# PSUM pool re-dealt by phase, with convolution, chunk-input and gate intermediates moved to PSUM and the dt projection rebuilt on float32r

A Trainium2 kernel in Tile, reviewed for correctness before it was run.

## The reference

~~~python
import math
import jax, jax.numpy as jnp
from jax import lax
import numpy as np
D_MODEL = 1024
BATCH = 1
SEQ = 1024
DEPTH = 1
DEC_BATCH = 8
DEC_SEQ = 8
PAST_LEN = 8192
PAGE_SIZE = 128
D_INNER = D_MODEL
HEAD_DIM = 64
N_HEADS = D_INNER // HEAD_DIM
N_GROUPS = 2
HEADS_PER_GROUP = N_HEADS // N_GROUPS
D_STATE = 128
CONV_WIDTH = 4
CONV_DIM = D_INNER + 2 * N_GROUPS * D_STATE
SSD_CHUNK = 128
D_POOL = D_MODEL // 2
POOL_WINDOWS = (2, 4, 8, 16)
N_POOL_GROUPS = len(POOL_WINDOWS)
POOL_GROUP = D_POOL // N_POOL_GROUPS
POOL_HIST = max(POOL_WINDOWS) - 1
N_BRANCHES = 2
EPS = 1e-6
IN_SPLITS = (D_INNER, CONV_DIM, N_HEADS, D_POOL, D_POOL, N_BRANCHES * D_MODEL)
D_IN_PROJ = sum(IN_SPLITS)
IN_OFFSETS = tuple(int(v) for v in np.cumsum(IN_SPLITS)[:-1])
kernel_name = 'hybrid_ssd_pool_gated_decoder_step'
F32 = jnp.float32
def _rmsnorm(x, g):
    xf = x.astype(F32)
    xf = xf * lax.rsqrt(jnp.mean(xf * xf, axis=-1, keepdims=True) + EPS)
    return (xf * g.astype(F32)).astype(x.dtype)
def _causal_conv(xbc, buf, conv_w, conv_b):
    L = xbc.shape[1]
    ext = jnp.concatenate([buf.astype(xbc.dtype), xbc], axis=1)
    extf = ext.astype(F32)
    w = conv_w.astype(F32)
    out = conv_b.astype(F32)
    for k in range(CONV_WIDTH):
        out = out + extf[:, k:k + L] * w[k]
    return jax.nn.silu(out), ext[:, -(CONV_WIDTH - 1):]
def _ssd(x, dt, a, b_in, c_in, h0):
    bsz, l = x.shape[0], x.shape[1]
    q = math.gcd(l, SSD_CHUNK)
    nc = l // q
    xr = (x * dt[..., None]).reshape(bsz, nc, q, N_GROUPS, HEADS_PER_GROUP, HEAD_DIM)
    adt = (dt * a).reshape(bsz, nc, q, N_GROUPS, HEADS_PER_GROUP)
    acum = jnp.cumsum(adt, axis=2)
    bc = b_in.reshape(bsz, nc, q, N_GROUPS, D_STATE)
    cc = c_in.reshape(bsz, nc, q, N_GROUPS, D_STATE)
    causal = jnp.tril(jnp.ones((q, q), dtype=bool))[None, None, :, :, None, None]
    seg = acum[:, :, :, None] - acum[:, :, None, :]
    decay = jnp.exp(jnp.where(causal, seg, -jnp.inf))
    cb = jnp.einsum('bclgn,bcsgn->bclsg', cc, bc)
    y_diag = jnp.einsum('bclsg,bclsgr,bcsgrp->bclgrp', cb, decay, xr)
    decay_to_end = jnp.exp(acum[:, :, -1:] - acum)
    chunk_states = jnp.einsum('bcsgn,bcsgr,bcsgrp->bcgrpn', bc, decay_to_end, xr)
    chunk_decay = jnp.exp(acum[:, :, -1])
    def step(h, inp):
        st, dec = inp
        return h * dec[..., None, None] + st, h
    h0r = h0.reshape(bsz, N_GROUPS, HEADS_PER_GROUP, HEAD_DIM, D_STATE)
    h_final, h_in = lax.scan(step, h0r, (jnp.moveaxis(chunk_states, 1, 0), jnp.moveaxis(chunk_decay, 1, 0)))
    h_in = jnp.moveaxis(h_in, 0, 1)
    y_off = jnp.einsum('bclgn,bcgrpn,bclgr->bclgrp', cc, h_in, jnp.exp(acum))
    y = (y_diag + y_off).reshape(bsz, l, N_HEADS, HEAD_DIM)
    return y, h_final.reshape(bsz, N_HEADS, HEAD_DIM, D_STATE)
def _mamba_branch(z, xbc, dt_raw, conv_buf, ssm_state, conv_w, conv_b, dt_bias, a_log, d_skip, ssm_norm):
    bsz, L, _ = z.shape
    xbc_act, new_conv = _causal_conv(xbc, conv_buf, conv_w, conv_b)
    xs = xbc_act[..., :D_INNER].reshape(bsz, L, N_HEADS, HEAD_DIM)
    bm = xbc_act[..., D_INNER:D_INNER + N_GROUPS * D_STATE].reshape(bsz, L, N_GROUPS, D_STATE)
    cm = xbc_act[..., D_INNER + N_GROUPS * D_STATE:].reshape(bsz, L, N_GROUPS, D_STATE)
    dt = jax.nn.softplus(dt_raw.astype(F32) + dt_bias.astype(F32))
    a = -jnp.exp(a_log.astype(F32))
    y, new_ssm = _ssd(xs, dt, a, bm, cm, ssm_state.astype(F32))
    y = y + d_skip.astype(F32)[:, None] * xs
    y = y.reshape(bsz, L, D_INNER) * jax.nn.silu(z.astype(F32))
    yg = y.reshape(bsz, L, N_GROUPS, D_INNER // N_GROUPS)
    yg = yg * lax.rsqrt(jnp.mean(yg * yg, axis=-1, keepdims=True) + EPS)
    y = yg.reshape(bsz, L, D_INNER) * ssm_norm.astype(F32)
    return y, new_conv, new_ssm
def _pool_branch(u, g, buf, pos0, pool_mix, pool_scale):
    bsz, L, _ = u.shape
    ext = jnp.concatenate([buf.astype(u.dtype), u], axis=1)
    extf = ext.astype(F32)
    csum = jnp.concatenate([jnp.zeros((bsz, 1, D_POOL), F32), jnp.cumsum(extf, axis=1)], axis=1)
    hi = csum[:, POOL_HIST + 1:]
    pos = jnp.arange(L, dtype=jnp.int32) + pos0
    means = []
    for k, w in enumerate(POOL_WINDOWS):
        sl = slice(k * POOL_GROUP, (k + 1) * POOL_GROUP)
        lo = csum[:, POOL_HIST + 1 - w:POOL_HIST + 1 - w + L, sl]
        cnt = jnp.minimum(pos + 1, w).astype(F32)
        means.append((hi[..., sl] - lo) / cnt[None, :, None])
    tok = extf[:, POOL_HIST:].reshape(bsz, L, N_POOL_GROUPS, POOL_GROUP)
    pooled = jnp.stack(means, axis=2) - tok
    mixed = jnp.einsum('blkc,kcd->blkd', pooled, pool_mix.astype(F32)).reshape(bsz, L, D_POOL)
    out = mixed * pool_scale.astype(F32) * jax.nn.silu(g.astype(F32))
    return out, ext[:, -POOL_HIST:]
def _layer(x, conv_buf, ssm_state, pool_buf, pos0, norm_pre, w_in, conv_w, conv_b, dt_bias, a_log,
           d_skip, ssm_norm, w_branch_a, pool_mix, pool_scale, w_branch_b, w_out, norm_post):
    h = _rmsnorm(x, norm_pre)
    proj = jnp.einsum('bld,de->ble', h, w_in)
    z, xbc, dt_raw, u, g, gates = jnp.split(proj, IN_OFFSETS, axis=-1)
    ya, new_conv, new_ssm = _mamba_branch(z, xbc, dt_raw, conv_buf, ssm_state, conv_w, conv_b,
                                          dt_bias, a_log, d_skip, ssm_norm)
    yb, new_pool = _pool_branch(u, g, pool_buf, pos0, pool_mix, pool_scale)
    pa = jnp.einsum('ble,ed->bld', ya.astype(x.dtype), w_branch_a)
    pb = jnp.einsum('ble,ed->bld', yb.astype(x.dtype), w_branch_b)
    gate_a, gate_b = jnp.split(gates, N_BRANCHES, axis=-1)
    merged = jax.nn.sigmoid(gate_a) * pa + jax.nn.sigmoid(gate_b) * pb
    out = jnp.einsum('bld,de->ble', merged, w_out)
    y = x + _rmsnorm(out, norm_post)
    return y, new_conv, new_ssm.astype(x.dtype), new_pool
def setup_inputs(seed: int = 0) -> dict:
    key = jax.random.key(seed)
    ks = jax.random.split(key, 24)
    nrm = lambda k, shp, s: s * jax.random.normal(k, shp, F32)
    dt0 = jnp.exp(jax.random.uniform(ks[9], (DEPTH, N_HEADS), F32, math.log(1e-3), math.log(1e-1)))
    return {
        'x_prompt': nrm(ks[0], (BATCH, SEQ, D_MODEL), 1.0),
        'x_sample': nrm(ks[1], (DEC_BATCH, DEC_SEQ, D_MODEL), 1.0),
        'state_conv': nrm(ks[2], (DEPTH, DEC_BATCH, CONV_WIDTH - 1, CONV_DIM), 1.0),
        'state_ssm': nrm(ks[3], (DEPTH, DEC_BATCH, N_HEADS, HEAD_DIM, D_STATE), 0.1),
        'state_pool': nrm(ks[4], (DEPTH, DEC_BATCH, POOL_HIST, D_POOL), 1.0),
        'norm_pre': 1.0 + nrm(ks[5], (DEPTH, D_MODEL), 0.02),
        'w_in': nrm(ks[6], (DEPTH, D_MODEL, D_IN_PROJ), D_MODEL ** -0.5),
        'conv_w': nrm(ks[7], (DEPTH, CONV_WIDTH, CONV_DIM), CONV_WIDTH ** -0.5),
        'conv_b': nrm(ks[8], (DEPTH, CONV_DIM), 0.02),
        'dt_bias': dt0 + jnp.log(-jnp.expm1(-dt0)),
        'a_log': jnp.log(jax.random.uniform(ks[10], (DEPTH, N_HEADS), F32, 1.0, 16.0)),
        'd_skip': 1.0 + nrm(ks[11], (DEPTH, N_HEADS), 0.02),
        'ssm_norm': 1.0 + nrm(ks[12], (DEPTH, D_INNER), 0.02),
        'w_branch_a': nrm(ks[13], (DEPTH, D_INNER, D_MODEL), D_INNER ** -0.5),
        'pool_mix': nrm(ks[14], (DEPTH, N_POOL_GROUPS, POOL_GROUP, POOL_GROUP), POOL_GROUP ** -0.5),
        'pool_scale': 1.0 + nrm(ks[15], (DEPTH, D_POOL), 0.02),
        'w_branch_b': nrm(ks[16], (DEPTH, D_POOL, D_MODEL), D_POOL ** -0.5),
        'w_out': nrm(ks[17], (DEPTH, D_MODEL, D_MODEL), D_MODEL ** -0.5),
        'norm_post': 1.0 + nrm(ks[18], (DEPTH, D_MODEL), 0.02),
    }
def reference(x_prompt, x_sample, state_conv, state_ssm, state_pool, norm_pre, w_in, conv_w, conv_b,
              dt_bias, a_log, d_skip, ssm_norm, w_branch_a, pool_mix, pool_scale, w_branch_b, w_out,
              norm_post):
    yp, ys = x_prompt, x_sample
    conv_p, ssm_p, pool_p, conv_s, ssm_s, pool_s = [], [], [], [], [], []
    for i in range(DEPTH):
        params = (norm_pre[i], w_in[i], conv_w[i], conv_b[i], dt_bias[i], a_log[i], d_skip[i], ssm_norm[i],
                  w_branch_a[i], pool_mix[i], pool_scale[i], w_branch_b[i], w_out[i], norm_post[i])
        dt_ = x_prompt.dtype
        zc = jnp.zeros((BATCH, CONV_WIDTH - 1, CONV_DIM), dt_)
        zs = jnp.zeros((BATCH, N_HEADS, HEAD_DIM, D_STATE), dt_)
        zq = jnp.zeros((BATCH, POOL_HIST, D_POOL), dt_)
        yp, c1, s1, q1 = _layer(yp, zc, zs, zq, 0, *params)
        ys, c2, s2, q2 = _layer(ys, state_conv[i], state_ssm[i], state_pool[i], PAST_LEN, *params)
        conv_p.append(c1); ssm_p.append(s1); pool_p.append(q1)
        conv_s.append(c2); ssm_s.append(s2); pool_s.append(q2)
    return (yp, ys, jnp.stack(conv_p), jnp.stack(ssm_p), jnp.stack(pool_p),
            jnp.stack(conv_s), jnp.stack(ssm_s), jnp.stack(pool_s))
_first_inputs = setup_inputs
def setup_inputs(seed=0):
    import zlib
    import numpy as np
    out = dict(_first_inputs(seed))
    spreads = {}
    factors = {}
    for name, (base, spread) in spreads.items():
        noise = np.random.default_rng([zlib.crc32(name.encode()), seed]).standard_normal(out[name].shape)
        drawn = base * np.exp(spread * noise) if base else spread * noise
        out[name] = __import__('jax').numpy.asarray(drawn.astype(out[name].dtype))
    for name, factor in factors.items():
        out[name] = (out[name] * factor).astype(out[name].dtype)
    return out
_narrow_inputs = setup_inputs
def setup_inputs(seed=0):
    out = dict(_narrow_inputs(seed))
    wider = {'d_skip': 5.84, 'ssm_norm': 5.3, 'pool_scale': 9.86, 'norm_post': 4.62}
    for name, times in wider.items():
        mean = out[name].mean()
        out[name] = (mean + times * (out[name] - mean)).astype(out[name].dtype)
    return out
_drawn_inputs = setup_inputs
def setup_inputs(seed=0):
    import zlib
    import numpy as np
    out = dict(_drawn_inputs(seed))
    spreads = {}
    factors = {}
    for name, (base, spread) in spreads.items():
        noise = np.random.default_rng([zlib.crc32(name.encode()), seed]).standard_normal(out[name].shape)
        drawn = base * np.exp(spread * noise) if base else spread * noise
        out[name] = __import__('jax').numpy.asarray(drawn.astype(out[name].dtype))
    for name, factor in factors.items():
        out[name] = (out[name] * factor).astype(out[name].dtype)
    return out
~~~

## The kernel before

This version passed the check below.

Parts that the change does not touch are left out, as marked.

~~~python
from collections import defaultdict
from contextlib import ExitStack
import concourse.bass as bass
import concourse.tile as tile
from concourse import mybir
from concourse._compat import with_exitstack
from concourse.masks import make_identity
F32 = mybir.dt.float32
F32R = mybir.dt.float32r
I32 = mybir.dt.int32
AF = mybir.ActivationFunctionType
ALU = mybir.AluOpType
D_MODEL = 1024
KD = 8
LP = 1024
DB, DS = 8, 8
NS = DB * DS
LT = LP + NS
CHUNKS = ((0, 256), (256, 640), (640, LT))
CTILES = ((0, 1), (2, 3, 4), (5, 6, 7, 8))
EPS = 1e-6
C_Z, C_X, C_B, C_C, C_DT, C_U, C_G, C_GA, C_GB = 0, 1024, 2048, 2304, 2560, 2576, 3088, 3600, 4624
WINDOWS = (2, 4, 8, 16)
HIST = 15
ZP = 13
ZQ = 8
class Slots:
    def __init__(self, pool, tag, n):
        self.pool, self.tag, self.free = pool, tag, n
@with_exitstack
# ... lines 31 to 36 left out
):
    nc = tc.nc
    ctx.enter_context(tc.manual_schedule())
    cst = ctx.enter_context(tc.tile_pool(name="cst", bufs=1))
    sm = ctx.enter_context(tc.tile_pool(name="sm", bufs=6))
    zp = ctx.enter_context(tc.tile_pool(name="zp", bufs=ZP))
    rp = ctx.enter_context(tc.tile_pool(name="rp", bufs=6))
    wp = ctx.enter_context(tc.tile_pool(name="wp", bufs=2))
    dp = ctx.enter_context(tc.tile_pool(name="dp", bufs=1, space=bass.MemoryType.DRAM))
    px = ctx.enter_context(tc.tile_pool(name="px", bufs=2, space=bass.MemoryType.PSUM))
    uid = [0]
    def nm(s):
        uid[0] += 1
        return f"{s}_{uid[0]}"
    big = [Slots(zp, "z", ZP)]
    owner = {}
    def zt(shape=(128, LT), dt=F32):
        for s in big:
            if s.free:
                s.free -= 1
                t = s.pool.tile(list(shape), dt, tag=s.tag, name=nm(s.tag))
                owner[id(t)] = (s, t)
                return t
        raise AssertionError("no slot is free")
    def zfree(*ts):
        for t in ts:
            owner.pop(id(t))[0].free += 1
    def rt(n=384):
        return rp.tile([128, 512], F32, tag="r", name=nm("r"))[:, 0:n]
    def mt(shape, dt=F32):
        return sm.tile(shape, dt, tag="m", name=nm("m"))
    def ct(shape, name, dt=F32):
        return cst.tile(shape, dt, name=name)
    def bank(tag):
        return px.tile([128, 512], F32, tag=tag, name=nm(tag))
    def tiny(shape):
        return sm.tile(shape, F32, tag="t", name=nm("t"))
    def split(hi, lo, src, eng=None):
        nc.scalar.copy(hi, src)
        (eng or nc.vector).tensor_tensor(lo, src, hi.bitcast(F32), op=ALU.subtract)
    def bc(ap, n):
        return ap.unsqueeze(len(ap.shape)).to_broadcast(list(ap.shape) + [n])
    main, pe, post = [], defaultdict(list), defaultdict(list)
    def at(slot, fn, *args, key=1):
        post[slot].append((key, len(post[slot]), fn, args))
    def at_pe(slot, fn, *args, first=False):
        pe[slot].insert(0 if first else len(pe[slot]), (fn, args))
    mtags = ["m0"]
    def psum_main():
        t = mtags.pop(0)
        mtags.append(t)
        return bank(t)
    class Slab:
        def __init__(self, src, col, kn):
            self.src, self.col, self.kn = src, col, kn
        def dma(self, raw=None):
            self.raw = wp.tile([128, 8, 128], F32, tag="raw", bufs=1, name=nm("raw")) if raw is None else raw
            nc.sync.dma_start(self.raw[:, 0:self.kn],
                              self.src.rearrange("(k p) e -> p k e", p=128)[:, 0:self.kn, self.col:self.col + 128])
        def conv(self, eng=None):
            self.hi = wp.tile([128, 8, 128], F32R, tag="whi", name=nm("whi"))
            self.lo = wp.tile([128, 8, 128], F32R, tag="wlo", name=nm("wlo"))
            n = self.kn
            split(self.hi[:, 0:n], self.lo[:, 0:n], self.raw[:, 0:n], eng)
        def w(self, k, p):
            return (self.lo if p == 2 else self.hi)[:, k]
# ... lines 103 to 121 left out
    hp_ctx = tc.tile_pool(name="hp", bufs=1)
    hpool = hp_ctx.__enter__()
    Hhi = hpool.tile([128, KD, LT], F32R, name="Hhi")
    Hlo = hpool.tile([128, KD, LT], F32R, name="Hlo")
    def hrhs(k, p):
        return (Hlo if p == 1 else Hhi)[:, k]
    sb_ctx = tc.tile_pool(name="sb", bufs=1, side="right")
    sb = sb_ctx.__enter__()
    hst = sb.tile([128, 4, 256], F32, name="hst")
    es = sb.tile([128, 8, NS], F32, name="es")
    s0_ctx = tc.tile_pool(name="s0", bufs=1, side="right")
    s1 = s0_ctx.__enter__()
    cur = {}
    def stl(shape, tag, bufs):
        return cur["s"].tile(shape, F32, tag=tag, bufs=bufs, name=nm(tag))
# ... lines 137 to 140 left out
    nc.gpsimd.memset(ones, 1.0)
    def rsqrt(dst, ssq, n, scale):
        nc.gpsimd.tensor_scalar(dst, ssq, scale, EPS, op0=ALU.mult, op1=ALU.add)
        nc.gpsimd.tensor_tensor(dst, dst, half[0:n, 0:dst.shape[1]], op=ALU.pow)
# ... lines 145 to 152 left out
    def N(t):
        n = 128 if t < 8 else NS
        sq, rs = tiny([128, 1]), tiny([128, 1])
        xn = s1.tile([128, D_MODEL], F32, tag="xn", bufs=4, name=nm("xn"))
# ... lines 157 to 192 left out
    histc = [sm.tile([128, 6, 24], F32, tag="hist", bufs=2, name=nm("histc")) for _ in range(2)]
# ... lines 194 to 215 left out
    def hist_dma():
        for hf in range(2):
            hr = pbox["h", hf] = s1.tile([24, 768], F32, tag="xn", bufs=4, name=nm("xn"))
# ... lines 219 to 225 left out
    def params_T():
        ps = bank("pst")
        nc.tensor.transpose(ps[:, 0:72], pbox["p"], ident[0:72, 0:72])
        nc.vector.tensor_scalar(par[:, 0:60], ps[:, 0:60], 0.5, None, op0=ALU.mult)
        nc.vector.tensor_copy(par[:, 60:72], ps[:, 60:72])
    def hist_T():
        for hf in range(2):
            ps = bank("pst")
            for i in range(6):
                nc.tensor.transpose(ps[:, 24 * i:24 * i + 24], pbox["h", hf][:, 128 * i:128 * i + 128], ident[0:24, 0:24])
            nc.vector.tensor_copy(histc[hf], ps[:, 0:144].rearrange("p (i k) -> p i k", i=6))
        nc.scalar.activation(na, na, AF.Exp)
        nc.vector.tensor_scalar(na, na, -1.0, None, op0=ALU.mult)
    X, Bt, Ct = [None] * 8, [None] * 2, [None] * 2
    class Conv:
        def __init__(self, i):
            self.i, self.slab = i, Slab(w_in[0], C_X + 128 * i, 8)
            self.R, self.A = {}, {}
        def alloc(self):
            o = self.o = zt()
            i = self.i
            if i < 8:
                X[i] = o
            elif i < 10:
                Bt[i - 8] = o
            else:
                Ct[i - 10] = o
        def group(self, c):
            t, box = group3(self.slab, c, hrhs)
            at(t + 1, self.evac, c, box, key=0)
            at(t + 2, self.taps, c, key=5)
            at(t + 3, self.fin, c, key=1)
            return t
        def evac(self, c, box):
            a, b = CHUNKS[c]
            i = self.i
            n = min(b, LP) - a
            w = n if c < 2 else n + 88
            ps = box["ps"]
            if c == 0:
                self.alloc()
            R = self.R[c] = rt(3 + w)
            if c == 0:
                nc.gpsimd.memset(R[:, 0:3], 0.0)
            else:
                m = CHUNKS[c - 1][1] - CHUNKS[c - 1][0]
                nc.gpsimd.tensor_copy(R[:, 0:3], self.R[c - 1][:, m:m + 3])
            nc.scalar.copy(R[:, 3:3 + n], ps[:, 0:n])
            if c == 2:
                Rs = R[:, 3 + n:].rearrange("p (b q) -> p b q", q=11)
                nc.gpsimd.tensor_copy(Rs[:, :, 0:3], histc[i // 6][:, i % 6].rearrange("p (b k) -> p b k", b=8))
                nc.scalar.copy(Rs[:, :, 3:11], ps[:, n:n + NS].rearrange("p (b t) -> p b t", b=8))
                nc.gpsimd.tensor_copy(coll[:, i, 0:3], R[:, n:n + 3])
                nc.gpsimd.tensor_copy(coll[:, i, 3:27].rearrange("p (b k) -> p b k", b=8), Rs[:, :, 8:11])
            A = self.A[c] = rt(w)
            nc.scalar.activation(A, R[:, 0:w], AF.Identity, bias=cb(i), scale=cw(0, i))
        def taps(self, c):
            i, R, A = self.i, self.R[c], self.A[c]
            w = A.shape[1]
            for k in range(1, 4):
                nc.vector.scalar_tensor_tensor(A, R[:, k:k + w], cw(k, i), A, op0=ALU.mult, op1=ALU.add)
        def fin(self, c):
            a, b = CHUNKS[c]
            n = min(b, LP) - a
            A = self.A[c]
            T = rt(A.shape[1])
            nc.scalar.activation(T, A, AF.Tanh)
            nc.vector.scalar_tensor_tensor(self.o[:, a:a + n], T[:, 0:n], 1.0, A[:, 0:n], op0=ALU.add, op1=ALU.mult)
            if c == 2:
                v = lambda t: bass.AP(t.tensor, t[:, n + 3:n + 4].offset, [list(t.ap[0]), [11, 8], [1, 8]])
                nc.vector.scalar_tensor_tensor(self.o[:, LP:LT].rearrange("p (b t) -> p b t", b=8), v(T), 1.0, v(A),
                                               op0=ALU.add, op1=ALU.mult)
    dtv = ct([128, 9, 16], "dtv")
    acm = ct([128, 9, 16], "acm")
    dte = ct([128, 9, 16], "dte")
    cdec = ct([128, 9, 16], "cdec")
    dscr = dp.tile([2, 128, 128], F32, name="dscr")
    dss = dp.tile([2, 16, NS], F32, name="dss")
    class DtStep:
        def load(self):
            self.w = s1.tile([128, 8, 32], F32, tag="dst", name="dst")
            nc.gpsimd.memset(self.w, 0.0)
            nc.sync.dma_start(self.w[:, :, 0:16], w_in[0].rearrange("(k p) e -> p k e", p=128)[:, :, C_DT:C_DT + 16])
        def sums(self, k):
            self.h[k] = zt()
            (nc.gpsimd if k % 2 else nc.vector).tensor_tensor(self.h[k], Hhi[:, k].bitcast(F32), Hlo[:, k].bitcast(F32), op=ALU.add)
        def group(self):
            box = {}
            self.h = [None] * 8
            def emit():
                for c, (a, b) in enumerate(CHUNKS):
                    ps = box[c] = bank(("m0", "pyo", "pyo")[c])
                    for k in range(8):
                        i = k % 4
                        nc.tensor.matmul(ps[32 * i:32 * i + 32, 0:b - a], self.w[:, k], self.h[k][:, a:b], start=k < 4,
                                         stop=k > 3, tile_position=(0, 32 * i))
                zfree(*self.h)
            main.append(emit)
            t = len(main) - 1
            for k in range(8):
                at(t - (4, 4, 3, 3, 3, 2, 2, 2)[k], self.sums, k, key=0.5)
            at(t + 1, self.evac, box, key=0)
            at_pe(t + 3, self.tok)
            at(t + 3, self.softplus)
            at_pe(t + 5, self.cums)
            at(t + 5, self.cums_post)
            at_pe(t + 6, self.rowsT)
            at(t + 6, self.rows_post, key=4)
            at(t + 7, self.store)
            at(t + 8, common_a, key=6)
            at(t + 9, common_b, key=6)
            at(t + 11, common_c, key=6)
        def evac(self, box):
            self.dtr = zt()
            self.tmp = zt((128, 5, 9, 16))
            nc.gpsimd.memset(self.tmp[64:128, 0, 8], 0.0)
            for c, (a, b) in enumerate(CHUNKS):
                nc.scalar.copy(self.dtr[:, a:b], box[c][:, 0:b - a])
        def tok(self):
            self.pd = [bank("pst"), bank("pst"), bank("pyo")]
            for t in range(9):
                n = 128 if t < 8 else NS
                nc.tensor.transpose(self.pd[t // 4][0:n, 128 * (t % 4):128 * (t % 4) + 128], self.dtr[:, 128 * t:128 * t + n], ident)
            zfree(self.dtr)
        def softplus(self):
            v, tt, u, e, r = (self.tmp[:, i] for i in range(5))
            self.adt = v
            for i, p in enumerate(self.pd):
                n, m = (128, 4) if i < 2 else (NS, 1)
                d = v[0:n, 4 * i:4 * i + m]
                nc.vector.tensor_reduce(d, p[0:n, 0:128 * m].rearrange("p (t i h) -> p t h i", t=m, i=4)[:, :, 0:16],
                                        axis=mybir.AxisListType.X, op=ALU.add)
                nc.vector.tensor_tensor(d, d, bias_b[0:n].unsqueeze(1).to_broadcast([n, m, 16]), op=ALU.add)
            nc.scalar.activation(tt, v, AF.Abs)
            nc.scalar.activation(tt, tt, AF.Exp, scale=-1.0)
            nc.vector.tensor_scalar(u, tt, 1.0, None, op0=ALU.add)
            nc.vector.tensor_scalar(e, u, 1.0, None, op0=ALU.subtract)
            nc.vector.tensor_tensor(e, tt, e, op=ALU.subtract)
            nc.vector.reciprocal(r, u)
            nc.vector.tensor_tensor(e, e, r, op=ALU.mult)
            nc.scalar.activation(u, u, AF.Ln)
            nc.vector.tensor_tensor(e, e, u, op=ALU.add)
            nc.vector.scalar_tensor_tensor(dtv, v, 0.0, e, op0=ALU.max, op1=ALU.add)
            nc.vector.tensor_tensor(v, dtv, na.unsqueeze(1).to_broadcast([128, 9, 16]), op=ALU.mult)
        def cums(self):
            ps = self.pc = bank("pst")
            nc.tensor.matmul(ps[:, 0:128], tri, self.adt[:, 0:8], start=True, stop=True)
            nc.tensor.matmul(ps[:, 128:144], btri, self.adt[:, 8], start=True, stop=True)
            nc.tensor.matmul(ps[:, 144:272], ones, self.adt[:, 0:8], start=True, stop=True)
            nc.tensor.matmul(ps[:, 272:288], bones, self.adt[:, 8], start=True, stop=True)
        def cums_post(self):
            ps = self.pc
            flat = lambda a: a.rearrange("p t h -> p (t h)")
            nc.vector.tensor_copy(flat(acm), ps[:, 0:144])
            nc.scalar.activation(flat(cdec), ps[:, 144:288], AF.Exp)
            nc.vector.tensor_tensor(flat(dte), ps[:, 144:288], flat(acm), op=ALU.subtract)
            nc.scalar.activation(dte, dte, AF.Exp)
        def rowsT(self):
            p = self.pr = bank("pst")
            nc.tensor.transpose(p[:, 0:128], acm[:, 0:8].rearrange("p t h -> p (t h)"), ident)
            nc.tensor.transpose(p[0:16, 128:192], acm[0:64, 8], ident[0:64, 0:64])
            zfree(self.tmp)
        def rows_post(self):
            self.r, p = zt((128, 2, 192)), self.pr
            for n, sl in ((128, slice(0, 128)), (16, slice(128, 192))):
                nc.vector.tensor_copy(self.r[0:n, 0, sl], p[0:n, sl])
                nc.scalar.activation(self.r[0:n, 1, sl], p[0:n, sl], AF.Exp)
        def store(self):
            for i in range(2):
                nc.sync.dma_start(dscr[i], self.r[:, i, 0:128])
                nc.sync.dma_start(dss[i], self.r[0:16, i, 128:192])
            zfree(self.r)
    BTs, CBs = {}, {}
    class Unit:
        def __init__(self, c, u):
            self.c, self.u, self.g = c, u, u // 2
            self.cols = slice(128 * c, 128 * c + 128)
            self.hd = slice(4 * u, 4 * u + 4)
            self.rows = slice(16 * c + 4 * u, 16 * c + 4 * u + 4)
        def place(self, t):
            at(t - 4, self.load_a, key=-5)
            at(t - 3, self.decay, key=9)
            at(t - 1, self.load_e, key=-13 if self.g else -4)
            at(t - 2, self.mask, key=1)
            if self.u % 2 == 0 and self.c == 0:
                at_pe(t - 4 - (self.g == 0), self.bcT, 0)
                at(t - 4, self.bc_post, 0, key=0 if self.g else 3)
            at_pe(t - 2, self.xT, first=self.g == 1)
            at(t - 2, self.xprod, key=1.5)
            at(t - 1, self.xsplit, key=0 if self.g else -8)
            at(t - 2, self.prep, key=-1 if self.g else 0)
            if self.u % 2 == 0 and self.c < 7:
                at(t - 2, self.bc_post, self.c + 1, key=-2.4 if self.g else 0.6)
            at_pe(t, self.mats)
            at(t, self.fade, key=-1)
            at(t, self.out, key=0.2)
            at(t, self.state, key=0.4)
            if self.c == 7:
                at_pe(t + 2, self.endT)
                at(t + 2, self.end)
        def bcT(self, c, p=None):
            p = self.pb = bank("xb") if p is None else p
            cols = slice(128 * c, 128 * c + 128)
            B, C = Bt[self.g][:, cols], Ct[self.g][:, cols]
            nc.tensor.transpose(p[:, 256:384], B, ident)
            nc.tensor.matmul(p[:, 384:512], B, C, start=True, stop=True)
        def bc_post(self, c):
            p = self.pb
            B = BTs[c, self.g] = mt([128, 2, 128], F32R)
            split(B[:, 0], B[:, 1], p[:, 256:384])
            CB = CBs[c, self.g] = stl([128, 128], "cb", 4)
            nc.vector.tensor_tensor(CB, p[:, 384:512], tri, op=ALU.mult)
        def load_a(self):
            if self.g and self.c % 5 > 2:
                q = 512 * (self.u % 2)
                self.A = smp["z"][self.c % 5 - 3][:, q:q + 512].rearrange("p (h l) -> p h l", h=4)
# ... lines 442 to 450 left out
        def xT(self):
            p = self.px = bank("xb")
            for i in range(2):
                nc.tensor.transpose(p[:, 128 * i:128 * i + 128], X[2 * self.u + i][:, self.cols], ident)
            if self.u % 2 == 0 and self.c < 7:
                self.bcT(self.c + 1, p)
        def prep(self):
            v = lambda t: t.rearrange("p (a h q) -> p a h q", h=4, q=64)
            if self.g and self.c % 3 == 2:
                x0, xx = rt(256), rt(512)
            else:
                x0, xx = stl([128, 256], "sx", 4), stl([128, 512], "sy", 4)
            x0, self.xx = v(x0)[:, 0], v(xx.bitcast(F32R))
            self.x0 = x0
            nc.vector.tensor_tensor(x0, self.px[:, 0:256].rearrange("p (h q) -> p h q", h=4), bc(dtv[:, self.c, self.hd], 64), op=ALU.mult)
        def xprod(self):
            self.x1 = rt(256).rearrange("p (h q) -> p h q", h=4)
            nc.gpsimd.tensor_tensor(self.x1, self.x0, bc(dte[:, self.c, self.hd], 64), op=ALU.mult)
        def xsplit(self):
            split(self.xx[:, 0], self.xx[:, 1], self.x1)
        def decay(self):
            A = self.A
            for h in range(4):
                hh = 4 * self.u + h
                nc.scalar.activation(A[:, h], A[:, h], AF.Relu, bias=acm[:, self.c, hh:hh + 1], scale=-1.0)
            nc.scalar.activation(A, A, AF.Exp, scale=-1.0)
        def mask(self):
            A = self.A
            nc.gpsimd.tensor_tensor(A, A, CBs[self.c, self.g].unsqueeze(1).to_broadcast([128, 4, 128]), op=ALU.mult)
        def mats(self):
            py = self.py = bank("pyo")
            x0, A = self.x0, self.A
            hs = hst[:, self.u]
            for i in range(2):
                for q in range(2):
                    nc.tensor.matmul(py[64 * q:64 * q + 64, 128 * i:128 * i + 128], x0[:, 2 * i + q], A[:, 2 * i + q], start=True, stop=True)
            if self.c:
                for i in range(2):
                    nc.tensor.matmul(py[:, 256 + 128 * i:384 + 128 * i], hs[:, 128 * i:128 * i + 128], Ct[self.g][:, self.cols], start=True, stop=True)
            self.ps = bank("pst")
            B = BTs[self.c, self.g]
            for i, (a, b) in enumerate(((0, 0), (0, 1), (1, 0))):
                nc.tensor.matmul(self.ps[:, 0:256], B[:, a], self.xx[:, b].rearrange("p h q -> p (h q)"), start=i == 0, stop=i == 2)
        def fade(self):
            if self.c:
                hv = hst[:, self.u].rearrange("p (h q) -> p h q", h=4)
                nc.gpsimd.tensor_tensor(hv, hv, bc(cdec[:, self.c, self.hd], 64), op=ALU.mult)
        def state(self):
            hs = hst[:, self.u]
            if self.c == 0:
                nc.vector.tensor_copy(hs, self.ps[:, 0:256])
            else:
                nc.vector.tensor_tensor(hs, hs, self.ps[:, 0:256], op=ALU.add)
        def out(self):
            py = self.py
            if self.c:
                E = self.E
                nc.vector.tensor_tensor(E, py[:, 256:512].rearrange("p (i l) -> p i l", i=2), E, op=ALU.mult)
                nc.vector.tensor_tensor(E, py[:, 0:256].rearrange("p (i l) -> p i l", i=2), E, op=ALU.add)
            for i in range(2):
                j = 2 * self.u + i
                xv = X[j][:, self.cols]
                nc.vector.scalar_tensor_tensor(xv, xv, dsk[:, j:j + 1], self.E[:, i] if self.c else py[:, 128 * i:128 * i + 128],
                                               op0=ALU.mult, op1=ALU.add)
        def endT(self):
            p = self.pe = bank("pst")
            for i in range(2):
                nc.tensor.transpose(p[:, 128 * i:128 * i + 128], hst[:, self.u, 128 * i:128 * i + 128], ident)
        def end(self):
            so = mt([128, 2, 128])
            nc.vector.tensor_copy(so, self.pe[:, 0:256].rearrange("p (i n) -> p i n", i=2))
            u = self.u
            dst = ssm_p[0, 0].rearrange("h p n -> (h p) n")[256 * u:256 * u + 256].rearrange("(i r) n -> r i n", i=2)
            nc.sync.dma_start(dst, so)
    SC = slice(LP, LT)
    smp = {}
    zs = ct([128, 8, NS], "zs")
    def common_a():
        for q in range(2):
            src = dss[1].rearrange("(i q) l -> q i l", q=2)[q]
            nc.sync.dma_start(es[64 * q:64 * q + 64], src.partition_broadcast(64))
        M = smp["M"] = zt((64, 16, NS))
        nc.sync.dma_start(M, dss[0].partition_broadcast(64))
    def common_b():
        M = smp["M"]
        nc.vector.tensor_tensor(M, M, bc(acm[0:64, 8], NS), op=ALU.subtract)
        nc.vector.tensor_scalar(M, M, 0.0, None, op0=ALU.min)
    def common_c():
        nc.scalar.activation(smp["M"], smp["M"], AF.Exp)
    def common_pe(g):
        p = smp["p"] = bank("pst")
        nc.tensor.transpose(p[0:64, 0:128], Bt[g][:, SC], ident)
        nc.tensor.matmul(p[0:64, 128:192], Bt[g][:, SC], Ct[g][:, SC], start=True, stop=True)
    def common_post(g):
        p, M = smp["p"], smp["M"]
        bst = smp["B", g] = ct([64, 128], f"bst{g}")
# ... lines 547 to 557 left out
    class Pair:
# ... lines 559 to 581 left out
        def bk(self):
            K, B = stl([96, 2, 4, 128], "bk", 1), mt([64, 2, 128], F32R)
            K = smp["K"] = K.bitcast(F32R)
# ... lines 585 to 604 left out
        def xsplit(self):
            x0 = smp["x0", self.g]
            x1 = rt(512)[0:64]
            S = smp["xs"] = smp["z"][3][0:96, 0:1024].rearrange("p (a x) -> p a x", a=2)
# ... lines 609 to 643 left out
        def fold(self):
            j, py = self.j, self.py
            for q in range(2):
                nc.tensor.matmul(py[64 * q:64 * q + 64, 128:192], smp["x0", self.g][:, 64 * (2 * (j % 4) + q):64 * (2 * (j % 4) + q) + 64],
                                 smp["M"][:, 2 * j + q], start=True, stop=True)
            nc.tensor.transpose(py[:, 0:128], self.y2, ident)
        def out(self):
            j, py = self.j, self.py
            tm = mt([128, NS])
            xv = X[j][:, SC]
            v = lambda t: t.rearrange("p (f c t) -> p f c t", f=2, c=4)
            nc.vector.tensor_tensor(v(tm), py[:, 0:128].rearrange("p (c f t) -> p f c t", c=4, t=8)[:, 0:2], v(es[:, j]), op=ALU.mult)
            nc.vector.tensor_tensor(tm, py[:, 128:192], tm, op=ALU.add)
            nc.vector.scalar_tensor_tensor(xv, xv, dsk[:, j:j + 1], tm, op0=ALU.mult, op1=ALU.add)
        def store(self):
            j = self.j
            nc.sync.dma_start(ssm_s[0, :, 2 * j:2 * j + 2].rearrange("b h p n -> (h p) b n"), self.h0)
    class ZTile:
        def __init__(self, j):
            self.j, self.slab = j, Slab(w_in[0], C_Z + 128 * j, 8)
        def group(self, c):
            t, box = group3(self.slab, c, hrhs)
            at(t + 1, self.gate, c, box, key=2)
            return t
        def gate(self, c, box):
            a, b = CHUNKS[c]
            n = min(b, LP) - a
            ps = box["ps"]
            T = rt(b - a)
            nc.scalar.activation(T, ps[:, 0:b - a], AF.Tanh, scale=0.5)
            nc.vector.scalar_tensor_tensor(T[:, 0:n], T[:, 0:n], 1.0, ps[:, 0:n], op0=ALU.add, op1=ALU.mult)
            xv = X[self.j][:, a:a + n]
            nc.vector.scalar_tensor_tensor(xv, xv, 0.5, T[:, 0:n], op0=ALU.mult, op1=ALU.mult)
            if c == 2:
                nc.vector.scalar_tensor_tensor(zs[:, self.j], T[:, n:n + NS], 1.0, ps[:, n:n + NS], op0=ALU.add, op1=ALU.mult)
    yhl = {}
    class Norm:
        def __init__(self, g):
            self.g = g
        def place(self, sq, sm, rs, sc):
            for c in range(3):
                at(sq[c], self.squares, c, key=3)
                at_pe(sm[c], self.sums, c, first=self.g == 0 and c == 1)
                at(sm[c], self.collect, c, key=0)
            at(rs, self.rstd, key=1)
            for c in range(3):
                at(sc[c] - 1, self.diag, c, key=-6)
                at_pe(sc[c], self.spread, c)
                at(sc[c] + (self.g == 0 and c == 2), self.scale, c, key=3)
        def squares(self, c):
            a, b = CHUNKS[c]
            s = self.s = rt(b - a)
            nc.scalar.activation(s, X[4 * self.g][:, a:b], AF.Square)
            for i in range(1, 4):
                q = rt(b - a)
                nc.scalar.activation(q, X[4 * self.g + i][:, a:b], AF.Square)
                nc.vector.tensor_tensor(s, s, q, op=ALU.add)
            self.h = [rt(b - a).bitcast(F32R) for _ in range(2)]
            split(self.h[0], self.h[1], s)
        def sums(self, c):
            p = self.p = bank("pst" if self.g or c == 1 else "pyo")
            for i in range(2):
                nc.tensor.matmul(p[:, 0:CHUNKS[c][1] - CHUNKS[c][0]], ones_r, self.h[i], start=i == 0, stop=i == 1)
# ... lines 707 to 757 left out
    def branch_a0(m):
        slab = Slab(w_branch_a[0, 0:512], 128 * m, 4)
        def fin(c, box):
            a, b = CHUNKS[c]
            if c == 0:
# ... lines 763 to 768 left out
    def gate_a(m):
        slab = Slab(w_in[0], C_GA + 128 * m, 8)
        def fin(c, box):
            a, b = CHUNKS[c]
            if m == 0 and c == 0:
# ... lines 774 to 780 left out
    def branch_a1(m):
        slab = Slab(w_branch_a[0, 512:1024], 128 * m, 4)
        def fin(c, box):
            a, b = CHUNKS[c]
            v = mg[m][:, a:b]
# ... lines 786 to 805 left out
    def pool_T():
# ... lines 807 to 809 left out
        for k in range(0, 4, 2):
            h = sm.tile([128, 2, 120], F32, tag="hist", bufs=2, name=nm("histp"))
# ... lines 812 to 815 left out
    class Pool:
# ... lines 817 to 837 left out
        def windows(self, c, box):
# ... lines 839 to 844 left out
            U = rt(HIST + n)
# ... lines 846 to 859 left out
            while s < w:
                e = 2 * s - 1
                T = rt(HIST + n)
                nc.vector.tensor_tensor(T[:, e:], S[:, e:], S[:, e - s:HIST + n - s], op=ALU.add)
                S = T
# ... lines 865 to 873 left out
            if c == 2:
                S, s = Us, 1
                while s < w:
                    e = 2 * s - 1
                    T = mt([128, 8, 23])
                    nc.vector.tensor_tensor(T[:, :, e:], S[:, :, e:], S[:, :, e - s:23 - s], op=ALU.add)
                    S = T
# ... lines 881 to 933 left out
    def gate_b(m, prev=None):
        slab = Slab(w_in[0], C_GB + 128 * m, 8)
        def fin(c, box):
            a, b = CHUNKS[c]
            if c == 0:
# ... lines 939 to 947 left out
    def branch_b(m):
        slab = Slab(w_branch_b[0], 128 * m, 4)
        def fin(c, box):
            a, b = CHUNKS[c]
            v, s = mg[m][:, a:b], sgb[m][:, a:b]
# ... lines 953 to 970 left out
    loads = {"W": lambda i: cv[i].slab.dma(raw1[:, 0:1024].rearrange("p (k e) -> p k e", k=8) if i else None),
             "X": load_x, "Q": lambda i: params_dma()}
    for w in "X0 X1 X2 X3 W0 Q0 X4 W1 X5 X6 X7 X8".split():
        loads[w[0]](int(w[1]))
    def H(i):
        nc.tensor.matmul(bank("m0")[:, 0:128], ident, ident, start=True, stop=True)
    def R(e):
        nb = bank("m0")
        nc.tensor.matmul(nb, ones[0:1], nrow[:, 512 * e:512 * e + 512], start=True, stop=True)
        nc.vector.tensor_copy(npre[:, 512 * e:512 * e + 512], nb)
    steps.update({"H": H, "R": R, "W": lambda i: cv[i].slab.conv(nc.gpsimd), "V": lambda i: cv[i].slab.conv(nc.vector),
                  "P": lambda i: params_T(), "K": lambda i: consts()})
    plan = ("R0 N0 R1 H0 N1 D0 H0 T0 U0 S1 N2 H0 S2 T1 N3 U2 T2 F0 W0 S3 E0 U1 E1 H0 T3 H0 U3 N4 F1 D4 W1 | "
            "T4 E2 E3 F2 N5 E4 N6 S5 P0 S6 F3 U4 F4 | "
            "U5 T5 | "
            "T6 N7 F5 K0 U6 D7 T7 E5 | "
            "N8 S8 T8 U7 E7 U8 E6 E8 F6 F8 F7")
    for slot, part in enumerate(plan.split("|")):
        for w in part.split():
            fn, n = steps[w[0]], int(w[1])
            if slot:
                at_pe(slot, fn, n)
            else:
                fn(n)
    for c in range(3):
        for i in range(2):
            cv[i].group(c)
    at_pe(5, hist_T)
    at(1, zfree, raw1, key=9)
    at(0, cv[8].slab.dma, key=5)
    dts = DtStep()
    at(3, dts.load, key=5)
    at(2, hist_dma, key=5)
    at(5, zfree, npre, key=9)
    for i in (8, 10, 2, 3):
        for c in range(3):
            cv[i].group(c)
        if i == 8:
            dts.group()
    p2 = len(main)
    for i in (9, 11, 4, 5, 6, 7):
        for c in range(3):
            cv[i].group(c)
    for n in range(16):
        Unit(n // 2, n % 2).place(p2 + 3 + n)
    at_pe(20, common_pe, 0, first=True)
    at(20, common_post, 0, key=6)
    at_pe(p2 + 10, common_pe, 1, first=True)
    at(p2 + 10, common_post, 1, key=6)
    def reuse(g):
        zfree(Bt[g], Ct[g])
        if g == 0:
            smp["z"] = [zt(), zt()]
        else:
            smp["z"] += [zt(), zt(dt=F32R)]
    at(p2 + 19, pad_c, 0, key=8)
    at(p2 + 19, reuse, 0, key=9)
    p3 = len(main)
    at(p3 + 4, pad_c, 1, key=8)
    zts = [ZTile(j) for j in range(8)]
    for j in range(4):
        for c in range(3):
            zts[j].group(c)
    for c in range(8):
        for q in range(2):
            Unit(c, 2 + q).place(p3 + 3 + c + q)
    def open_s():
        s0_ctx.__exit__(None, None, None)
        cur["c"] = tc.tile_pool(name="s1", bufs=1, side="right")
        cur["s"] = cur["c"].__enter__()
    at(9, open_s, key=9)
    def swap_s():
        cur["c"].__exit__(None, None, None)
        smp["ctx"] = tc.tile_pool(name="s2", bufs=1, side="right")
        cur["s"] = smp["ctx"].__enter__()
        reuse(1)
    at(p3 + 11, swap_s, key=0.8)
    p4 = len(main)
    for j in range(4, 8):
        for c in range(3):
            zts[j].group(c)
    def gate_s(j):
        xv = X[j][:, SC]
        nc.vector.scalar_tensor_tensor(xv, xv, 0.5, zs[:, j], op0=ALU.mult, op1=ALU.mult)
    for j in range(8):
        pr = Pair(j)
        pr.tx = p3 + 13 + j // 4
        t = p3 + 15 + j + j // 4
        pr.place(t)
        at(max(t + 1, p3 + 3 * j + 3), gate_s, j, key=8)
    def end_s():
# ... lines 1062 to 1064 left out
        zq = ctx.enter_context(tc.tile_pool(name="zq", bufs=ZQ, side="right"))
# ... lines 1066 to 1128 left out
    def open_t():
        hp_ctx.__exit__(None, None, None)
        tp = tbox["p"] = ctx.enter_context(tc.tile_pool(name="tp", bufs=1))
        for k in range(8):
            Whi[k] = tp.tile([128, D_MODEL], F32R, name=f"wohi{k}")
            Wlo[k] = tp.tile([128, D_MODEL], F32R, name=f"wolo{k}")
            ms[k] = tp.tile([128, 128], F32R, name=f"ms{k}")
# ... lines 1136 to 1163 left out
    class Out:
# ... lines 1165 to 1196 left out
        def half(self, e, box):
# ... lines 1198 to 1211 left out
            elif e == 1 and len(self.parts) == 3:
                nc.gpsimd.tensor_tensor(sq[:, 0:1], sq[:, 0:1], sq[:, 1:2], op=ALU.add)
        def fin(self):
            n, e = self.n, len(self.parts) - 1
            rs, sq = self.rs[0:n], self.sq[0:n]
# ... lines 1217 to 1219 left out
            for a, b, w in cut:
# ... lines 1221 to 1226 left out
                (nc.scalar if w else nc.sync).dma_start(outs[self.t][:, a:b], o)
            zfree(self.x, self.o)
    ot = [Out(t) for t in range(9)]
    boxes = [(o, e, {}) for o in ot[:2] for e in range(2)]
    for ks in (range(3), range(3, 8)):
        main.append(lambda ks=ks: [o.mats(e, box, ks) for o, e, box in boxes])
    for o, e, box in boxes:
        if e == 0:
            at(p9 + 1, o.load, key=5)
        o.tail(p9 + 1, e, box)
    at(p9 - 1, tags, "m0", "pyo", "xb", "pst", key=9)
    for t in (2, 8, 3, 4, 5, 6, 7):
        ot[t].place()
    sl = slabs
    for n in range(2, len(sl)):
        tp_, prev = sl[n - 1]
        t_conv = tp_ if n > 2 else 4
        at(t_conv, sl[n][1].conv, nc.vector if sl[n][0] >= p5 else nc.gpsimd, key=3)
        if n + 1 < len(sl):
            at(t_conv, sl[n + 1][1].dma, key=4)
    for t in range(len(main) + 2):
        for fn, args in pe[t]:
            fn(*args)
        if t < len(main):
            main[t]()
        for _, _, fn, args in sorted(post[t], key=lambda x: x[:2]):
            fn(*args)
_INS = ['x_prompt', 'x_sample', 'state_conv', 'state_ssm', 'state_pool', 'norm_pre', 'w_in', 'conv_w', 'conv_b',
        'dt_bias', 'a_log', 'd_skip', 'ssm_norm', 'w_branch_a', 'pool_mix', 'pool_scale', 'w_branch_b', 'w_out', 'norm_post']
_OUTS = [((1, 1024, 1024), 'float32'), ((8, 8, 1024), 'float32'), ((1, 1, 3, 1536), 'float32'),
         ((1, 1, 16, 64, 128), 'float32'), ((1, 1, 15, 512), 'float32'), ((1, 8, 3, 1536), 'float32'),
         ((1, 8, 16, 64, 128), 'float32'), ((1, 8, 15, 512), 'float32')]
def kernel(**inputs):
    import numpy as _np
    import concourse.bacc as _bacc
    import concourse.tile as _tile
    from concourse import mybir as _mybir
    from concourse.bass_utils import run_bass_kernel_spmd as _run
    nc = _bacc.Bacc("TRN2", target_bir_lowering=False, num_devices=1)
    arrays, args = {}, []
    for name in _INS:
        a = _np.ascontiguousarray(inputs[name])
        arrays[f"in_{name}_dram"] = a
        args.append(nc.dram_tensor(f"in_{name}_dram", a.shape, _mybir.dt.from_np(a.dtype), kind="ExternalInput").ap())
    for i, (shape, dtype) in enumerate(_OUTS):
        dt = _mybir.dt.from_np(_np.dtype(dtype))
        args.append(nc.dram_tensor(f"out_{i}_dram", shape, dt, kind="ExternalOutput").ap())
# ... lines 1274 to 1278 left out
~~~

## The change

The change takes load off SBUF and GpSimd. PSUM tags `xb` and `pst` move to a pool that is closed and reopened, so that during the convolution phase two banks can hold the convolution accumulator `cva`. The scaled chunk inputs, the chunk output sum and the z gate are formed in place in PSUM. The dt projection drops its eight fp32 `H` sums and multiplies one padded hi/lo float32r weight by `Hhi` and `Hlo`.

~~~diff
--- before.py
+++ after.py
@@ -66,9 +66,18 @@
     def mt(shape, dt=F32):
         return sm.tile(shape, dt, tag="m", name=nm("m"))
     def ct(shape, name, dt=F32):
         return cst.tile(shape, dt, name=name)
+    qx = {}
+    def deal(**bufs):
+        if qx:
+            qx["ctx"].__exit__(None, None, None)
+        qx["ctx"] = tc.tile_pool(name=nm("qx"), bufs=1, space=bass.MemoryType.PSUM)
+        qx["pool"], qx["bufs"] = qx["ctx"].__enter__(), bufs
+    deal(xb=2, pst=2)
     def bank(tag):
+        if tag in qx["bufs"]:
+            return qx["pool"].tile([128, 512], F32, tag=tag, bufs=qx["bufs"][tag], name=nm(tag))
         return px.tile([128, 512], F32, tag=tag, name=nm(tag))
     def tiny(shape):
         return sm.tile(shape, F32, tag="t", name=nm("t"))
     def split(hi, lo, src, eng=None):
@@ -253,9 +262,9 @@
         def group(self, c):
             t, box = group3(self.slab, c, hrhs)
             at(t + 1, self.evac, c, box, key=0)
             at(t + 2, self.taps, c, key=5)
-            at(t + 3, self.fin, c, key=1)
+            at(t + 3, self.fin, c, key=-0.5)
             return t
         def evac(self, c, box):
             a, b = CHUNKS[c]
             i = self.i
@@ -276,9 +285,9 @@
                 nc.gpsimd.tensor_copy(Rs[:, :, 0:3], histc[i // 6][:, i % 6].rearrange("p (b k) -> p b k", b=8))
                 nc.scalar.copy(Rs[:, :, 3:11], ps[:, n:n + NS].rearrange("p (b t) -> p b t", b=8))
                 nc.gpsimd.tensor_copy(coll[:, i, 0:3], R[:, n:n + 3])
                 nc.gpsimd.tensor_copy(coll[:, i, 3:27].rearrange("p (b k) -> p b k", b=8), Rs[:, :, 8:11])
-            A = self.A[c] = rt(w)
+            A = self.A[c] = bank("cva")[:, 0:w] if "cva" in qx["bufs"] and (self.i, c) != (7, 2) else rt(w)
             nc.scalar.activation(A, R[:, 0:w], AF.Identity, bias=cb(i), scale=cw(0, i))
         def taps(self, c):
             i, R, A = self.i, self.R[c], self.A[c]
             w = A.shape[1]
@@ -302,29 +311,25 @@
     dscr = dp.tile([2, 128, 128], F32, name="dscr")
     dss = dp.tile([2, 16, NS], F32, name="dss")
     class DtStep:
         def load(self):
-            self.w = s1.tile([128, 8, 32], F32, tag="dst", name="dst")
-            nc.gpsimd.memset(self.w, 0.0)
-            nc.sync.dma_start(self.w[:, :, 0:16], w_in[0].rearrange("(k p) e -> p k e", p=128)[:, :, C_DT:C_DT + 16])
-        def sums(self, k):
-            self.h[k] = zt()
-            (nc.gpsimd if k % 2 else nc.vector).tensor_tensor(self.h[k], Hhi[:, k].bitcast(F32), Hlo[:, k].bitcast(F32), op=ALU.add)
+            self.raw = s1.tile([128, 8, 16], F32, tag="dst", name="dst")
+            nc.sync.dma_start(self.raw, w_in[0].rearrange("(k p) e -> p k e", p=128)[:, :, C_DT:C_DT + 16])
+            self.w = s1.tile([128, 8, 128], F32R, tag="dsw", name="dsw")
+            nc.gpsimd.memset(self.w.bitcast(F32), 0.0)
+        def conv(self):
+            split(self.w[:, :, 0:16], self.w[:, :, 16:32], self.raw, nc.gpsimd)
         def group(self):
             box = {}
-            self.h = [None] * 8
             def emit():
                 for c, (a, b) in enumerate(CHUNKS):
                     ps = box[c] = bank(("m0", "pyo", "pyo")[c])
                     for k in range(8):
-                        i = k % 4
-                        nc.tensor.matmul(ps[32 * i:32 * i + 32, 0:b - a], self.w[:, k], self.h[k][:, a:b], start=k < 4,
-                                         stop=k > 3, tile_position=(0, 32 * i))
-                zfree(*self.h)
+                        for p, h in enumerate((Hhi, Hlo)):
+                            nc.tensor.matmul(ps[:, 0:b - a], self.w[:, k], h[:, k, a:b], start=k == 0 and p == 0,
+                                             stop=k == 7 and p == 1)
             main.append(emit)
             t = len(main) - 1
-            for k in range(8):
-                at(t - (4, 4, 3, 3, 3, 2, 2, 2)[k], self.sums, k, key=0.5)
             at(t + 1, self.evac, box, key=0)
             at_pe(t + 3, self.tok)
             at(t + 3, self.softplus)
             at_pe(t + 5, self.cums)
@@ -335,26 +340,25 @@
             at(t + 8, common_a, key=6)
             at(t + 9, common_b, key=6)
             at(t + 11, common_c, key=6)
         def evac(self, box):
-            self.dtr = zt()
+            self.dtr = zt((32, LT))
             self.tmp = zt((128, 5, 9, 16))
             nc.gpsimd.memset(self.tmp[64:128, 0, 8], 0.0)
             for c, (a, b) in enumerate(CHUNKS):
-                nc.scalar.copy(self.dtr[:, a:b], box[c][:, 0:b - a])
+                nc.scalar.copy(self.dtr[:, a:b], box[c][0:32, 0:b - a])
         def tok(self):
-            self.pd = [bank("pst"), bank("pst"), bank("pyo")]
+            self.pd = bank("pst")
             for t in range(9):
                 n = 128 if t < 8 else NS
-                nc.tensor.transpose(self.pd[t // 4][0:n, 128 * (t % 4):128 * (t % 4) + 128], self.dtr[:, 128 * t:128 * t + n], ident)
+                nc.tensor.transpose(self.pd[0:n, 32 * t:32 * t + 32], self.dtr[:, 128 * t:128 * t + n], ident[0:32, 0:32])
             zfree(self.dtr)
         def softplus(self):
             v, tt, u, e, r = (self.tmp[:, i] for i in range(5))
             self.adt = v
-            for i, p in enumerate(self.pd):
-                n, m = (128, 4) if i < 2 else (NS, 1)
-                d = v[0:n, 4 * i:4 * i + m]
-                nc.vector.tensor_reduce(d, p[0:n, 0:128 * m].rearrange("p (t i h) -> p t h i", t=m, i=4)[:, :, 0:16],
+            for n, t0, m in ((128, 0, 8), (NS, 8, 1)):
+                d = v[0:n, t0:t0 + m]
+                nc.vector.tensor_reduce(d, self.pd[0:n, 32 * t0:32 * t0 + 32 * m].rearrange("p (t i h) -> p t h i", t=m, i=2),
                                         axis=mybir.AxisListType.X, op=ALU.add)
                 nc.vector.tensor_tensor(d, d, bias_b[0:n].unsqueeze(1).to_broadcast([n, m, 16]), op=ALU.add)
             nc.scalar.activation(tt, v, AF.Abs)
             nc.scalar.activation(tt, tt, AF.Exp, scale=-1.0)
@@ -410,10 +414,9 @@
             if self.u % 2 == 0 and self.c == 0:
                 at_pe(t - 4 - (self.g == 0), self.bcT, 0)
                 at(t - 4, self.bc_post, 0, key=0 if self.g else 3)
             at_pe(t - 2, self.xT, first=self.g == 1)
-            at(t - 2, self.xprod, key=1.5)
-            at(t - 1, self.xsplit, key=0 if self.g else -8)
+            at(t - 2, self.xsplit, key=-0.9 if self.g else 0.1)
             at(t - 2, self.prep, key=-1 if self.g else 0)
             if self.u % 2 == 0 and self.c < 7:
                 at(t - 2, self.bc_post, self.c + 1, key=-2.4 if self.g else 0.6)
             at_pe(t, self.mats)
@@ -461,12 +464,11 @@
             else:
                 x0, xx = stl([128, 256], "sx", 4), stl([128, 512], "sy", 4)
             x0, self.xx = v(x0)[:, 0], v(xx.bitcast(F32R))
             self.x0 = x0
-            nc.vector.tensor_tensor(x0, self.px[:, 0:256].rearrange("p (h q) -> p h q", h=4), bc(dtv[:, self.c, self.hd], 64), op=ALU.mult)
-        def xprod(self):
-            self.x1 = rt(256).rearrange("p (h q) -> p h q", h=4)
-            nc.gpsimd.tensor_tensor(self.x1, self.x0, bc(dte[:, self.c, self.hd], 64), op=ALU.mult)
+            x = self.x1 = self.px[:, 0:256].rearrange("p (h q) -> p h q", h=4)
+            nc.vector.tensor_tensor(x0, x, bc(dtv[:, self.c, self.hd], 64), op=ALU.mult)
+            nc.vector.tensor_tensor(x, x0, bc(dte[:, self.c, self.hd], 64), op=ALU.mult)
         def xsplit(self):
             split(self.xx[:, 0], self.xx[:, 1], self.x1)
         def decay(self):
             A = self.A
@@ -504,14 +506,15 @@
         def out(self):
             py = self.py
             if self.c:
                 E = self.E
+                y = py[:, 0:256].rearrange("p (i l) -> p i l", i=2)
                 nc.vector.tensor_tensor(E, py[:, 256:512].rearrange("p (i l) -> p i l", i=2), E, op=ALU.mult)
-                nc.vector.tensor_tensor(E, py[:, 0:256].rearrange("p (i l) -> p i l", i=2), E, op=ALU.add)
+                nc.vector.tensor_tensor(y, y, E, op=ALU.add)
             for i in range(2):
                 j = 2 * self.u + i
                 xv = X[j][:, self.cols]
-                nc.vector.scalar_tensor_tensor(xv, xv, dsk[:, j:j + 1], self.E[:, i] if self.c else py[:, 128 * i:128 * i + 128],
+                nc.vector.scalar_tensor_tensor(xv, xv, dsk[:, j:j + 1], py[:, 128 * i:128 * i + 128],
                                                op0=ALU.mult, op1=ALU.add)
         def endT(self):
             p = self.pe = bank("pst")
             for i in range(2):
@@ -670,11 +673,11 @@
             n = min(b, LP) - a
             ps = box["ps"]
             T = rt(b - a)
             nc.scalar.activation(T, ps[:, 0:b - a], AF.Tanh, scale=0.5)
-            nc.vector.scalar_tensor_tensor(T[:, 0:n], T[:, 0:n], 1.0, ps[:, 0:n], op0=ALU.add, op1=ALU.mult)
+            nc.vector.scalar_tensor_tensor(ps[:, 0:n], T[:, 0:n], 1.0, ps[:, 0:n], op0=ALU.add, op1=ALU.mult)
             xv = X[self.j][:, a:a + n]
-            nc.vector.scalar_tensor_tensor(xv, xv, 0.5, T[:, 0:n], op0=ALU.mult, op1=ALU.mult)
+            nc.vector.scalar_tensor_tensor(xv, xv, 0.5, ps[:, 0:n], op0=ALU.mult, op1=ALU.mult)
             if c == 2:
                 nc.vector.scalar_tensor_tensor(zs[:, self.j], T[:, n:n + NS], 1.0, ps[:, n:n + NS], op0=ALU.add, op1=ALU.mult)
     yhl = {}
     class Norm:
@@ -999,8 +1002,9 @@
     at(1, zfree, raw1, key=9)
     at(0, cv[8].slab.dma, key=5)
     dts = DtStep()
     at(3, dts.load, key=5)
+    at(6, dts.conv, key=5)
     at(2, hist_dma, key=5)
     at(5, zfree, npre, key=9)
     for i in (8, 10, 2, 3):
         for c in range(3):
@@ -1015,9 +1019,9 @@
         Unit(n // 2, n % 2).place(p2 + 3 + n)
     at_pe(20, common_pe, 0, first=True)
     at(20, common_post, 0, key=6)
     at_pe(p2 + 10, common_pe, 1, first=True)
-    at(p2 + 10, common_post, 1, key=6)
+    at(p2 + 10, common_post, 1, key=-3)
     def reuse(g):
         zfree(Bt[g], Ct[g])
         if g == 0:
             smp["z"] = [zt(), zt()]
@@ -1025,8 +1029,10 @@
             smp["z"] += [zt(), zt(dt=F32R)]
     at(p2 + 19, pad_c, 0, key=8)
     at(p2 + 19, reuse, 0, key=9)
     p3 = len(main)
+    post[5].insert(0, (-99, -1, lambda: deal(xb=1, pst=1, cva=2), ()))
+    at(p3 + 1, lambda: deal(xb=2, pst=2), key=90)
     at(p3 + 4, pad_c, 1, key=8)
     zts = [ZTile(j) for j in range(8)]
     for j in range(4):
         for c in range(3):
@@ -1243,8 +1249,9 @@
         t_conv = tp_ if n > 2 else 4
         at(t_conv, sl[n][1].conv, nc.vector if sl[n][0] >= p5 else nc.gpsimd, key=3)
         if n + 1 < len(sl):
             at(t_conv, sl[n + 1][1].dma, key=4)
+    ctx.callback(lambda: qx["ctx"].__exit__(None, None, None))
     for t in range(len(main) + 2):
         for fn, args in pe[t]:
             fn(*args)
         if t < len(main):
~~~

## The check

The check is the build for the chip, then a run in the instruction-level simulator with its race detector on. The run must end, and the outputs must be finite and agree with the reference within bounds. The ways it can end:

A. it passes
B. a data race: two accesses to the same memory (SBUF, PSUM or DRAM) that nothing orders, a PSUM bank conflict among them
C. a semaphore race: a wait that different increments can meet, or an increment or clear that is not ordered with a wait and can change what the wait sees
D. deadlock or hang: instructions wait on each other for ever, whether the build finds the cycle, the simulator stops, or the run times out
E. NaN or inf turns up in an output or on the way
F. wrong values: finite, but they differ from the reference by more than the check allows
G. a read of memory that was never written or still holds another tile's data, or an access out of bounds
H. the build refuses the kernel: no space, an operand or instruction that the hardware rules do not allow, or a check of the builder such as low-precision accumulation
I. the chip stops the program with an error

## The review, before the run

**Bank count.** `px` keeps `m0` and `pyo`, two buffers each. `qx` holds either `xb=2, pst=2` or `xb=1, pst=1, cva=2`. Both layouts total eight banks. `qx` is opened after `px`, and its exit callback runs before `px` closes.

**Slots.** `p2` is 19 and `p3` is 37. The first deal heads post[5] and the second ends post[38].

**First deal.** The prologue plan ends in pe[4]. `hist_T`, in pe[5], evacuates both its `pst` tiles inside the function. No visible `xb` or `pst` tile crosses the deal.

**Second deal.**
- Convolution (7,1) runs at slot 35, and its `fin` is in post[38] at key -0.5.
- Convolution (7,2) would finish in post[39]; it is excluded by `(self.i, c) != (7, 2)` and uses `rt`.
- The first g=1 unit has t=40. Its `xT` is in pe[38], and `bc_post`, `prep` and `xsplit` have keys -2.4, -1 and -0.9.
- `endT` of the unit at t=36 is in pe[38] and is read by `end` in the same slot. The next `endT` comes after the deal.

**`cva`, two buffers.** Group t writes A in post[t+1] and last reads it in post[t+3] at key -0.5. Group t+2 allocates in post[t+3] at key 0. The new `fin` key makes two buffers enough, and neither ScalarE nor VectorE waits on its own later work. Width is at most 472 of 512.

**`xb=1`.** The initial g=0 `bcT` is in pe[17] and is read in post[18]. The g=0 `xT` calls occupy slots 20 to 35, one per slot, and all readers are in the same slot's post list. The g=1 `bcT` is alone in slot 36.

**`pst=1`.** `tok`, `cums`, `rowsT` and `common_pe(0)` are in slots 12, 14, 15 and 20; each is read in its own slot. The doubtful slot is 29, where pe holds `common_pe(1)`, then `mats`, then an `xT`. The `mats` tile waits for `common_post(1)`. At its old key 6 that would follow `prep` on VectorE, which waits for the `xT` behind `mats`: a cycle. At key -3 it precedes all compute of that slot, so the cycle is gone. This relies on per-engine ordering.

**PSUM operand rules.** `taps`, `fin`, `prep`, `xsplit`, `out` and `gate` each take at most one PSUM tensor input, write fp32 or (`xsplit`) float32r and run on ScalarE or VectorE. GpSimd's old `xprod` is removed, so GpSimd does not touch PSUM. Sharing a bank between the two engines already existed with `prep` and `bc_post`; Tile orders same-bank pairs.

**`sy` and `r` buffers.** `xx` is now written one slot earlier. In g=1 there are two units per slot, so at most four are live, and `sy` has four. With c%3==2 in `rt`, two units hold four slots and the gate one, of six.

**dt projection.** `w` is zeroed whole, then columns 0:16 and 16:32 get hi and lo in post[6]. It is read in main[9], before `open_s` in post[9]. Rows 0:32 of the result are whi·H and wlo·H. Nine 32-column transposes fill 288 columns of one bank, and the reduce over `i=2` adds the two halves. The sample tile uses 64 rows, and `tmp` rows 64:128 are still zeroed. All four partial products are kept, so precision holds.

**Space.** The `s0` pool grows by about 3.5 KiB. The later `s1` occupies the same side and looks at least as large, from the tags visible.

**Least trust.** `nc.gpsimd.memset(self.w.bitcast(F32), 0.0)` writes float32 into bytes that a float32r matmul reads. A builder check on float32r producers could object, though zero needs no rounding and nothing shown states such a check. After that comes slot 29.

A 74%, B 3%, C 1%, D 7%, E 2%, F 3%, G 3%, H 6%, I 1%.

Forecast: A.

## The result

The version passed the check. It also gave the right result on a Trainium2 chip.

## Which parts matter

Each of these was run through the same check:

- the change without its part at lines 339 to 356 (from `self.dtr = zt()`) of the kernel before: passed the check

## Why

The slot numbers below assume that each `group3` call adds one entry to `main`; its body is left out. Then `p2` is 19 and `p3` is 37.

**Two `cva` banks.** Group t writes A in post[t+1] at key 0, and group t+2 needs the same bank in post[t+3] at key 0. The last readers of group t are in `fin`, now at `at(t + 3, self.fin, c, key=-0.5)`, so they are issued first. With the old `key=1`, the Identity activation of group t+2 would stand ahead of group t's Tanh on ScalarE and wait for the bank that this Tanh has still to read. That is a deadlock by reading; it was not run.

**One `pst` bank in slot 29.** The code order in pe[29] is `common_pe(1)`, `mats` of the unit with t=29, then `xT` of the unit with t=31. The post list follows. `common_pe(1)` holds the bank and `mats` waits for `common_post(1)` to read it. At `key=-3` that read comes before the slot's `prep`, `xsplit` and `out`.

At the old `key=6` it would stand behind `prep` (VectorE) and the copy in `xsplit` (ScalarE). Both need `xT`, which is behind `mats` on TensorE. GpSimd cannot read PSUM, so either engine that could run `common_post` would close the cycle. Not run.

**What the run with a part left out adds.** With lines 339 to 356 as before, `tok` takes `[bank("pst"), bank("pst"), bank("pyo")]` in slot 12, while `pst` has one buffer. It passed. The second tile's transposes must wait for the first tile's reduce, which is later in code but first in `softplus`. So a tile that waits for a reader written further down need not be a deadlock; here no engine's order closes a cycle. It also shows that the new `tok` is not needed for a pass.

**The two deals.** The deal in post[5] has key -99, after `hist_T` in pe[5] has read both its tiles. The deal in post[38] has key 90. By then `end` of the t=36 unit, `fin` of convolution (7,1), and `bc_post`, `prep` and `xsplit` of the first g=1 unit have been issued. Convolution (7,2) has `fin` in post[39], and `(self.i, c) != (7, 2)` keeps it in `rt`. Without that test its A would be read after its pool had closed; not run.

**In-place work in PSUM.** The Trainium skill, "PSUM — Partial Sum Buffer", allows VectorE one PSUM tensor input and GpSimd no PSUM at all. `prep`, `xsplit`, `out`, `gate`, `taps` and `fin` keep to this, because the second tensor is in SBUF each time. The GpSimd `xprod`, which would now have a PSUM output, is gone. In `gate`, `zs` reads columns from n upward, which the in-place write to `ps[:, 0:n]` leaves alone.

**dt projection.** Rows 0:16 sum whi·(Hhi+Hlo) and rows 16:32 sum wlo·(Hhi+Hlo). The reduce over `i=2` adds the halves, so all four products are kept. The memset zeroes the padding columns, and only rows 0:32 are copied. In the left-out run all 128 rows are copied, but the old reduce takes h 0:16 of each group of 32 rows: rows 0:16 and three groups of zeros. Rows 16:32, the wlo products, are dropped there, and the run still passed, so the check as run does not show that the wlo half is needed or right.

**Not settled.** The bodies of `group3` and `common_post` and much of the later `pst` and `xb` use are left out. The pass covers them but does not show how. The key changes and the (7, 2) test were not removed one at a time.

## On a chip

The version also gave the right result on a Trainium2 chip, so the result of that run is settled. In general a simulator pass leaves open real engine timing. Nothing shown says whether the change is faster.

## The review in hindsight

The forecast was right. The deciding step was slot 29: "At its old key 6 that would follow `prep` on VectorE, which waits for the `xT` behind `mats`: a cycle. At key -3 it precedes all compute of that slot". The same method settled `cva` ("The new `fin` key makes two buffers enough") and the deal in post[38].

Two points were closed loosely. "This relies on per-engine ordering" was left as a reservation; the left-out run, with two `pst` tiles on one buffer in slot 12, supports it. "looks at least as large" stands in for a count of the `s1` pool, which the partly omitted code does not allow in full; the build settled the space.

The place named as least trusted, the float32 memset of `self.w.bitcast(F32)`, did no harm. The review itself said that no check against it was shown.

## What to carry to other kernels

When a PSUM tag drops to fewer buffers, list for each new tile the last reader of the tile it replaces, and follow each engine's own order for a path back to the waiter. In the left-out run here two tiles shared one buffer with no such path visible, and it passed. When pools are closed and reopened mid-kernel, check every tile whose last use falls in a later step than the close. When intermediates move to PSUM, check that GpSimd no longer touches them and that each VectorE instruction has at most one PSUM tensor input.
